# A change to a kernel

A Trainium2 kernel in raw Bass. Each change is traced through the code before it is run; then its result is given, and at the end why.

## The inputs

From the reference program:

~~~python
D_MODEL = 2048
BATCH = 1
SEQ = 256
DEPTH = 2
DEC_BATCH = 8
DEC_SEQ = 8
PAST_LEN = 2048
PAGE_SIZE = 128
N_MIXERS = 2
N_CONV_LAYERS = (DEPTH + 1) // 2
N_MLSTM_LAYERS = DEPTH // 2
CONV_WIDTH = 31
CONV_STATE = CONV_WIDTH - 1
N_HEADS = 8
DV_HEAD = D_MODEL // N_HEADS
DQK_HEAD = DV_HEAD // 2
CHUNK = 64
D_FF = -(-8 * D_MODEL // (3 * 256)) * 256
RMS_EPS = 1e-6
LN_EPS = 1e-5
kernel_name = 'hybrid_conformer_conv_mlstm_decoder_step'
_drawn_inputs = setup_inputs
def setup_inputs(seed: int = 0) -> dict:
    key = jax.random.key(seed)
    ks = iter(jax.random.split(key, 40))
    def nrm(shape, scale):
        return scale * jax.random.normal(next(ks), shape, jnp.float32)
    D = D_MODEL
    NC, NM = N_CONV_LAYERS, N_MLSTM_LAYERS
    HK = N_HEADS * DQK_HEAD
    HV = N_HEADS * DV_HEAD
    return {
        'x_prompt': nrm((BATCH, SEQ, D), 1.0),
        'x_sample': nrm((DEC_BATCH, DEC_SEQ, D), 1.0),
        'cache_conv': nrm((NC, DEC_BATCH, CONV_STATE, D), 0.5),
        'state_C': nrm((NM, DEC_BATCH, N_HEADS, DQK_HEAD, DV_HEAD), 0.3),
        'state_n': nrm((NM, DEC_BATCH, N_HEADS, DQK_HEAD), 0.3),
        'state_m': nrm((NM, DEC_BATCH, N_HEADS), 0.5),
        'conv_w_pw1': nrm((NC, D, 2 * D), D ** -0.5),
        'conv_b_pw1': nrm((NC, 2 * D), 0.02),
        'conv_w_dw': nrm((NC, CONV_WIDTH, D), CONV_WIDTH ** -0.5),
        'conv_b_dw': nrm((NC, D), 0.02),
        'conv_ln_g': 1.0 + nrm((NC, D), 0.05),
        'conv_ln_b': nrm((NC, D), 0.02),
        'conv_w_pw2': nrm((NC, D, D), D ** -0.5),
        'conv_b_pw2': nrm((NC, D), 0.02),
        'mlstm_w_q': nrm((NM, D, HK), D ** -0.5),
        'mlstm_w_k': nrm((NM, D, HK), D ** -0.5),
        'mlstm_w_v': nrm((NM, D, HV), D ** -0.5),
        'mlstm_w_o': nrm((NM, D, HV), D ** -0.5),
        'mlstm_w_i': nrm((NM, D, N_HEADS), D ** -0.5),
        'mlstm_b_i': -3.0 + nrm((NM, N_HEADS), 0.1),
        'mlstm_w_f': nrm((NM, D, N_HEADS), D ** -0.5),
        'mlstm_b_f': 3.0 + nrm((NM, N_HEADS), 0.1),
        'mlstm_g_norm': 1.0 + nrm((NM, HV), 0.05),
        'mlstm_w_out': nrm((NM, HV, D), HV ** -0.5),
        'ffn_w_gate': nrm((DEPTH, D, D_FF), D ** -0.5),
        'ffn_w_up': nrm((DEPTH, D, D_FF), D ** -0.5),
        'ffn_w_down': nrm((DEPTH, D_FF, D), D_FF ** -0.5),
        'norm_mix_pre': 1.0 + nrm((DEPTH, D), 0.05),
        'norm_mix_post': 1.0 + nrm((DEPTH, D), 0.05),
        'norm_ffn_pre': 1.0 + nrm((DEPTH, D), 0.05),
        'norm_ffn_post': 1.0 + nrm((DEPTH, D), 0.05),
    }
def setup_inputs(seed=0):
    import zlib
    import numpy as np
    out = dict(_drawn_inputs(seed))
    spreads = {}
    factors = {}
    for name, (base, spread) in spreads.items():
        noise = np.random.default_rng([zlib.crc32(name.encode()), seed]).standard_normal(out[name].shape)
        drawn = base * np.exp(spread * noise) if base else spread * noise
        out[name] = __import__('jax').numpy.asarray(drawn.astype(out[name].dtype))
    for name, factor in factors.items():
        out[name] = (out[name] * factor).astype(out[name].dtype)
    return out
~~~

## The kernel

This version passes the check below. Parts that the changes do not touch are left out, as marked.

~~~python
from contextlib import ExitStack
import concourse.bass as bass
from concourse import mybir
ALU = mybir.AluOpType
ACT = mybir.ActivationFunctionType
F32 = mybir.dt.float32
F32R = mybir.dt.float32r
P = 128
BIG = -1.0e30
AHEAD = 3
SLOTS = 4
BANKS = 4
# ... lines 13 to 23 left out
        p.unit0, p.group0, p.landed0 = unit, group, landed
# ... lines 25 to 41 left out
):
    _, TP, D = x_prompt.shape
    B, L, _ = x_sample.shape
    TS = B * L
    T = TP + TS
    C = D // P
    _, _, H, DK, DV = state_C.shape
    W = conv_w_dw.shape[1]
    TAIL = W - 1
# ... lines 51 to 67 left out
    LN_VAR = 3
# ... lines 69 to 74 left out
    with ctx:
        def sem(name):
            return ctx.enter_context(nc.semaphore(name))
# ... lines 78 to 96 left out
        branch = sb("branch", [P, C, T])
# ... lines 98 to 111 left out
        ident = sb("ident", [P, P])
        ones = sb("ones", [P, P])
        fold = sb("fold", [P, TS])
        eps = sb("eps", [P, 2])
# ... lines 116 to 118 left out
        rp = sb("rp", [P, T])
        root = sb("root", [P, T])
# ... lines 121 to 125 left out
        tA = sb("tA", [P, 2, T])
# ... lines 127 to 142 left out
        u_new = sb("u_new", [P, C, TS + TAIL], place=u_spare)
# ... lines 144 to 153 left out
        WIN, LANES, WSLOTS = TAIL + L, TP // L + B, 3
# ... lines 155 to 194 left out
        y_rows = sb("y_rows", [P, 3, D], place=here)
        table_mem = nc.dram_tensor("table_mem", [H, T + TS], F32).ap()
        PS = ctx.enter_context(nc.psum_tensor("PS", [P, 8, 512], F32))
        v_at = {}
        vec_dmas = []
        for k, (name, ap) in enumerate((("mix_pre", norm_mix_pre), ("mix_post", norm_mix_post),
# ... lines 201 to 203 left out
            vec_dmas.append((2 * C * k, 2 * C, 0, ap.rearrange("l (c p) -> (l c) p", p=P)))
        r0 = 0
        for name, ap, n in (("b_pw1", conv_b_pw1, 2 * C), ("b_dw", conv_b_dw, C), ("ln_g", conv_ln_g, C),
                            ("ln_b", conv_ln_b, C), ("b_pw2", conv_b_pw2, C), ("g_mh", mlstm_g_norm, C)):
            v_at[name] = P + r0
            vec_dmas.append((r0, n, 1, ap.rearrange("l (c p) -> (l c) p", p=P)))
# ... lines 210 to 214 left out
        raw_in = [sem(f"raw_in{s}") for s in range(SLOTS)]
        hi_done, lo_done, units_used = sem("hi_done"), sem("lo_done"), sem("units_used")
        bank_done = sem("bank_done")
        banks_read = sem("banks_read")
        x_in = [sem(f"x_in{k}") for k in range(4)]
        gain_in = sem("gain_in")
        vec_in, wdw_in, cache_in, gates_in, C0_in = (sem(n) for n in ("vec_in", "wdw_in", "cache_in", "gates_in", "C0_in"))
        consts_ready, vec_turned, vec_ready = sem("consts_ready"), sem("vec_turned"), sem("vec_ready")
        x_even, x_normed = sem("x_even"), sem("x_normed")
        x_turned, cache_turned, cache_ready = sem("x_turned"), sem("cache_turned"), sem("cache_ready")
        prep_scaled, prep_front, prep_act = sem("prep_scaled"), sem("prep_front"), sem("prep_act")
        prep_sq, prep_hi, prep_lo, prep_sum = sem("prep_sq"), sem("prep_hi"), sem("prep_lo"), sem("prep_sum")
        pair_sum = sem("pair_sum")
        stat_sum, stat_root, stat_inv, ln_step = sem("stat_sum"), sem("stat_root"), sem("stat_inv"), sem("ln_step")
        sums_clear = sem("sums_clear")
        br_out, br_sq, br_acc = sem("br_out"), sem("br_sq"), sem("br_acc")
        up_gate, up_silu, up_prod, up_hi, h_ready = (sem(n) for n in ("up_gate", "up_silu", "up_prod", "up_hi", "h_ready"))
        glu_in, glu_sig, u_laid, conv_step, conv_sq, conv_sum = (
            sem(n) for n in ("glu_in", "glu_sig", "u_laid", "conv_step", "conv_sq", "conv_sum"))
# ... lines 234 to 240 stand in the diff
            sem(n) for n in ("gate_mm", "row_dve", "row_act", "row_turned", "row_cols", "n0_turned"))
        fold_ready, qkv_read = sem("fold_ready"), sem("qkv_read")
        masks_ready, w_if_ready = sem("masks_ready"), sem("w_if_ready")
        table_out, table_in, scores, kv_turned = sem("table_out"), sem("table_in"), sem("scores"), sem("kv_turned")
        decay_in, decay_exp, qw_ready, n_placed = sem("decay_in"), sem("decay_exp"), sem("qw_ready"), sem("n_placed")
        kw_ready, kw_seq_ready, v_ready, prob_ready = sem("kw_ready"), sem("kw_seq_ready"), sem("v_ready"), sem("prob_ready")
        den_neg, den_max, den_inv, num_done, num_sq = (
            sem(n) for n in ("den_neg", "den_max", "den_inv", "num_done", "num_sq"))
        h_part, h_var, h_ln, h_rs, h_scale, h_act, h_dve, h_turned, hn_ready = (
            sem(n) for n in ("h_part", "h_var", "h_ln", "h_rs", "h_scale", "h_act", "h_dve", "h_turned", "hn_ready"))
        Cp_done, Cp_read, Cs_done, C_new, n_scaled, n_done = (
            sem(n) for n in ("Cp_done", "Cp_read", "Cs_done", "C_new", "n_scaled", "n_done"))
        o_gate = sem("o_gate")
        C_out, Cp_out, m_out, n_turned, n_copied, y_turned, y_copied, y_out, stored = (
            sem(n) for n in ("C_out", "Cp_out", "m_out", "n_turned", "n_copied", "y_turned", "y_copied", "y_out", "stored"))
# ... lines 256 to 262 left out
        def glu_read(c):
            return (banks_read if c % 2 else even_glu), c // 2 + 1
        def bank_of(group):
            return (group % 2) * BANKS
        def wait_bank(eng, p, g, m):
            if m < BANKS - 1:
                eng.wait_ge(bank_done, g * 3 + (3 * p.group0 + m + 1))
            else:
                eng.wait_ge(units_used, g * p.units + (p.unit0 + p.units))
# ... lines 272 to 366 left out
        def _(pool):
            g = nc.gpsimd
            g.memset(ident[:, :], 0.0).then_inc(consts_ready, 1)
# ... lines 370 to 373 left out
            g.memset(eps[:, 0:1], RMS_EPS).then_inc(consts_ready, 1)
            g.memset(eps[:, 1:2], LN_EPS).then_inc(consts_ready, 1)
# ... lines 376 to 386 left out
            pool.dma_start(conv_sample[0, :, 0:TAIL - L, :], cache_conv[0, :, L:TAIL, :]).then_inc(stored, 16)
# ... lines 388 to 419 left out
            pool.wait_ge(stat_root, 2)
            g.memset(accA[:, :], 0.0).then_inc(conv_sum, 1)
            g.memset(accB[:, :], 0.0).then_inc(conv_sum, 1)
            def conv_sums(c):
                pool.wait_ge(conv_sq, c + 1)
                pool.wait_ge(conv_sum, 2 * c + 2)
                g.tensor_tensor(accA[:, :], accA[:, :], branch[:, c, :], ALU.add).then_inc(conv_sum, 1)
# ... lines 427 to 430 left out
            for b in range(B):
                pool.dma_start(conv_sample[0, b, TAIL - L:TAIL, :], u_rows[b * L:(b + 1) * L, :]).then_inc(u_out, 16)
            pool.dma_start(conv_prompt[0, 0, :, :], u_rows[TS:TS + TAIL, :]).then_inc(u_out, 16)
            pool.wait_ge(prep_front, C // 2 * prep_no["qkv"] + 1)
# ... lines 435 to 505 left out
        def _(act):
            s = nc.scalar
            def split(p, quad, slot, n):
                act.wait_ge(raw_in[slot], landed(p, quad, slot))
                if not isinstance(n, int) or n >= UNSPLIT + SLOTS:
                    act.wait_ge(units_used, n - (SLOTS - 1))
                s.activation(hi[:, slot, :, :], raw[:, slot, :, :], ACT.Copy).then_inc(hi_done, 1)
            def stat(k, *pieces):
                act.wait_ge(stat_sum, k)
                for src, dst in pieces:
                    last = s.activation(dst, src, ACT.Sqrt, bias=eps[:, 0:1], scale=1.0 / D)
                    last.then_inc(stat_root, 1)
            def squares(p, local, group):
                b = bank_of(group)
                for m in range(BANKS):
                    chunk = local * BANKS + m
                    written = br_out if m < BANKS - 1 else banks_read
                    if p.name in ("pw2", "out"):
                        wait_bank(act, p, local, m)
                        if p.name == "pw2":
                            ins = s.activation(branch[:, chunk, :], PS[:, b + m, 0:T], ACT.Identity, bias=vec("b_pw2", chunk))
                        else:
                            ins = s.activation(branch[:, chunk, :], PS[:, b + m, 0:T], ACT.Copy)
                        ins.then_inc(written, 1)
                    act.wait_ge(written, out_count(p, local) + (m + 1) if m < BANKS - 1 else group + 1)
                    act.wait_ge(br_acc, acc_count(p, local, max(0, m - 1)))
                    s.activation(sq[:, 0, m % 2, :], branch[:, chunk, :], ACT.Square).then_inc(br_sq, 1)
            def last_squares(p, group):
# ... lines 534 to 536 left out
                for m in range(BANKS):
                    out = sq[:, m // 2, m % 2, :]
                    chunk = local * BANKS + m
                    if p.name in ("pw2", "out"):
                        wait_bank(act, p, local, m)
                        if p.name == "pw2":
                            ins = s.activation(out, PS[:, b + m, 0:T], ACT.Square, bias=vec("b_pw2", chunk))
                        else:
                            ins = s.activation(out, PS[:, b + m, 0:T], ACT.Square)
                    else:
                        if m < BANKS - 1:
                            act.wait_ge(br_out, out_count(p, local) + (m + 1))
                        else:
                            act.wait_ge(banks_read, group + 1)
                        ins = s.activation(out, branch[:, chunk, :], ACT.Square)
                    ins.then_inc(br_sq, 1)
            def post_root(k, group):
                act.wait_ge(stat_sum, k)
                s.activation(rp[:, :], PS[:, BANKS * (group % 2) + 3, 0:T], ACT.Abs_reciprocal_sqrt, bias=eps[:, 0:1],
                             scale=1.0 / D).then_inc(stat_root, 1)
            def plain_out(p, local, group):
                wait_bank(act, p, local, BANKS - 1)
                b = bank_of(group)
                s.activation(branch[:, bass.ds(local * BANKS, BANKS), :], PS[:, bass.ds(b, BANKS), 0:T],
                             ACT.Copy).then_inc(banks_read, 1)
            def up_first_half(e):
                act.wait_ge(up_gate, e + 1)
                s.activation(tA[:, :, :], tA[:, :, :], ACT.Silu).then_inc(up_silu, 1)
# ... lines 565 to 567 left out
            def glu_first():
                act.wait_ge(glu_in, 1)
                for i in range(2):
                    s.activation(tB[:, i, :], tB[:, i, :], ACT.Sigmoid, bias=vec("b_pw1", C + i)).then_inc(glu_sig, 1)
            def glu(c):
                act.wait_ge(*glu_read(c - 2))
                act.wait_ge(units_used, c * 4 + 4)
                s.activation(tB[:, c % 2, :], PS[:, bank_of(c // 2) + 2 * (c % 2) + 1, 0:T], ACT.Sigmoid,
                             bias=vec("b_pw1", C + c)).then_inc(glu_sig, 1)
            def lay_window(c):
# ... lines 578 to 581 left out
                past = bass.AP(tensor=u_prm, offset=c * (TAIL + TP), ap=[[C * (TAIL + TP), P], [1, WIN], [L, TP // L]])
# ... lines 583 to 585 left out
            def lay_diags():
                for i in range(2):
                    for d, j in tail_taps(i):
                        s.activation(diag(d), ident[:, :], ACT.Copy, scale=vec("w_dw", C - 2 + i + j * C)).then_inc(diag_ready, 1)
            def tail_square(i):
                act.wait_ge(tail_out, i + 1)
                s.activation(sq[:, 1, i, :], branch[:, C - 2 + i, :], ACT.Square).then_inc(conv_sq, 1)
            def conv_square(c):
# ... lines 594 to 596 left out
                s.activation(sq[:, 0, c % 2, :], branch[:, c, :], ACT.Square).then_inc(conv_sq, 1)
            def prep_square(name, j):
                if name != "pw1":
                    act.wait_ge(prep_front, C // 2 * prep_no[name] + j + 1)
# ... lines 601 to 605 left out
                s.activation(sq[:, j % 2, :, :], x[:, 2 * j:2 * j + 2, :], ACT.Square).then_inc(prep_sq, 1)
            def prep(name, j):
                q = C // 2 * prep_no[name] + j
                if name in ("pw1", "up0a", "qkv", "up1a"):
                    layer_norm = {"pw1": "mix_pre0", "up0a": "ffn_pre0", "qkv": "mix_pre1", "up1a": "ffn_pre1"}[name]
                    if name == "pw1" or j:
                        act.wait_ge(prep_front, q + 1)
                    for c in (2 * j, 2 * j + 1):
                        if name != "pw1" and c == 0:
                            act.wait_ge(first_front, posts.index(name) + 1)
                        elif name != "pw1" and c == 1:
                            last.then_inc(first_hi, 1)
                            act.wait_ge(prep_front, q + 1)
                        last = s.activation((xg0 if name == "pw1" else xh)[:, c, :], x[:, c, :], ACT.Copy,
                                            scale=vec(layer_norm, c))
                    last.then_inc(prep_hi, 1)
# ... lines 622 to 632 stand in the diff
                    last.then_inc(prep_act, 1)
                    act.wait_ge(prep_act, j + 1)
                    s.activation(xh[:, 2 * j:2 * j + 2, :], sq[:, j % 2, :, :], ACT.Copy).then_inc(prep_hi, 1)
                elif name == "out":
                    act.wait_ge(prep_front, q + 1)
                    s.activation(xh[:, 2 * j:2 * j + 2, :], hn[:, 2 * j:2 * j + 2, :], ACT.Copy).then_inc(prep_hi, 1)
            def preps(name, then=()):
                out = {j: [lambda j=j: prep(name, j)] for j in range(C // 2)}
                out[C // 2] = list(then)
                return out
            def qkv_root():
                act.wait_ge(stat_sum, 6)
                s.activation(rx[:, :], PS[:, 4, 0:T], ACT.Abs_reciprocal_sqrt, bias=eps[:, 0:1], scale=1.0 / D).then_inc(stat_root, 1)
            def stat_rx(k, group):
                b = BANKS * (group % 2)
                cut = 512 - T
                stat(k, (PS[:, b, T:512], root[:, 0:cut]), (PS[:, b + 1, T:2 * T - cut], root[:, cut:T]))
# ... lines 650 to 658 left out
            def cache_turn(j):
                act.wait_ge(cache_turned, j + 1)
                for i in range(2):
                    last = s.activation(u_smp[:, 2 * j + i, :, 0:TAIL], PS[:, 6 + j % 2, i * B * TAIL:(i + 1) * B * TAIL].rearrange(
                        "p (b t) -> p b t", b=B), ACT.Copy)
                last.then_inc(cache_ready, 1)
            def x_root():
                act.wait_ge(stat_sum, 1)
                s.activation(root[:, :], PS[:, 4, 0:T], ACT.Sqrt, bias=eps[:, 0:1], scale=1.0 / D).then_inc(stat_root, 2)
            before = {0: [lambda j=j: prep("pw1", j) for j in range(C // 2)]}
# ... lines 669 to 673 left out
            p = ph["pw2"]
# ... lines 675 to 677 left out
            for c in range(2, C):
                glu(c)
                lay_window(c)
                if c == C - 1:
                    for j in range(2):
                        split(p, 0, j, p.unit0 + j)
                conv_square(c - 2)
                if c == C - 6:
                    lay_diags()
            for b in range(B):
# ... lines 688 to 709 stand in the diff
            def ffn(l, k_stat, prev):
                a, da, b, db = (ph[f"{n}{l}{s_}"] for s_ in "ab" for n in ("up", "down"))
                before = preps(f"up{l}a")
                before[0] = [lambda: last_squares(prev, a.group0 - 1), lambda: post_root(k_stat, a.group0)] + before[0]
                window(a, 0, split, before)
                for up, down, start in ((a, da, 0), (b, db, 0)):
                    e0 = up_first[up.name]
                    def up_window(w):
                        return {0: [lambda: up_first_half(w + (e0 - 1))], 1: [lambda: up_second_half(w + (e0 - 1), w * 2 - 2)]}
                    if up is b:
                        window(b, 0, split, {0: [lambda: plain_out(da, da.groups - 1, da.group0 + da.groups - 1)]})
                    else:
                        before = {j: [lambda j=j: prep_square(f"up{l}a", 2 * j), lambda j=j: prep_square(f"up{l}a", 2 * j + 1)]
                                  for j in range(C // 4)}
                        before[C // 4] = [lambda: stat_rx(k_stat + 1, a.group0)]
# ... lines 725 to 731 left out
                    for w in range(1, down.groups):
                        f = plain_out if down is da else squares
                        window(down, w, split, {0: [lambda: f(down, w - 1, down.group0 + w - 1)]})
            act.wait_ge(u_out, 16 * (B + 1))
            ffn(0, 3, ph["pw2"])
            p = ph["qkv"]
            def row_gates():
                act.wait_ge(row_dve, 2)
                s.activation(f_abs[:, :], f_abs[:, :], ACT.Exp, scale=-1.0).then_inc(row_act, 1)
                act.wait_ge(row_act, 1)
                s.activation(f_abs[:, :], f_abs[:, :], ACT.Ln, bias=1.0).then_inc(row_act, 1)
# ... lines 743 to 747 left out
                s.activation(rows[:, T + TS:T + TS + TP], m_row[:, 0:TP], ACT.Exp, scale=-1.0)
                s.activation(spread(rows[:, T + TS + TP:T + TS + TP + P]), quarters(m_row[:, TP:T]), ACT.Exp, scale=-1.0).then_inc(row_act, 1)
# ... lines 750 to 755 left out
            def cell_squares(h):
                for i in range(3):
                    act.wait_ge(num_done, 3 * h + (i + 1))
                    last = s.activation(h_tok[:, i, :], PS[:, 4 + i, 0:DV], ACT.Square, accum_out=per_tok[:, 0, i:i + 1])
                last.then_inc(num_sq, 1)
            def cell_scale(h):
                act.wait_ge(h_var, h + 1)
                s.activation(per_tok[:, 5, :], per_tok[:, 4, :], ACT.Ln, bias=eps[:, 0:1], scale=1.0 / DV).then_inc(h_ln, 1)
                act.wait_ge(h_ln, h + 1)
                s.activation(per_tok[:, 6, :], per_tok[:, 5, :], ACT.Exp, scale=-0.5).then_inc(h_rs, 1)
                act.wait_ge(h_scale, h + 1)
                s.activation(h_tok[:, 0, :], PS[:, 4, 0:DV], ACT.Copy, scale=per_tok[:, 7, 0:1])
                s.activation(h_tok[:, 2, :], PS[:, 6, 0:DV], ACT.Copy, scale=per_tok[:, 7, 2:3]).then_inc(h_act, 1)
# ... lines 769 to 787 left out
            def o_gates(local):
                act.wait_ge(banks_read, ph["o"].group0 + local + 1)
# ... lines 790 to 811 left out
        def _(dve):
            v = nc.vector
            done = [None]
            def split(p, quad, slot, n):
                dve.wait_ge(hi_done, n + (1 - UNSPLIT))
                v.tensor_tensor(lo[:, slot, :, :], raw[:, slot, :, :], hi[:, slot, :, :].bitcast(F32),
                                ALU.subtract).then_inc(lo_done, 1)
                done[0] = n + (1 - UNSPLIT)
# ... lines 820 to 828 left out
            def add_branch(p, local, group):
                b = bank_of(group)
                for m in range(BANKS):
                    chunk = local * BANKS + m
                    wait_bank(dve, p, local, m)
                    v.tensor_tensor(branch[:, chunk, :], branch[:, chunk, :], PS[:, b + m, 0:T],
                                    ALU.add).then_inc(br_out if m < BANKS - 1 else banks_read, 1)
                add_squares(p, local)
            def last_out(p, group):
                local, b = p.groups - 1, bank_of(group)
                for m in range(BANKS):
                    chunk = local * BANKS + m
                    dve.wait_ge(br_sq, local * BANKS + (sq_no[p.name] * C + m + 1))
                    if p.name == "pw2":
                        ins = v.tensor_scalar(branch[:, chunk, :], PS[:, b + m, 0:T], vec("b_pw2", chunk), None, ALU.add)
                    else:
                        ins = v.tensor_copy(branch[:, chunk, :], PS[:, b + m, 0:T])
                    ins.then_inc(br_out if m < BANKS - 1 else banks_read, 1)
# ... lines 847 to 853 left out
            def last_add(p, group):
                local, b = p.groups - 1, bank_of(group)
                for m in range(BANKS):
                    chunk = local * BANKS + m
                    wait_bank(dve, p, local, m)
                    v.tensor_tensor(branch[:, chunk, :], branch[:, chunk, :], PS[:, b + m, 0:T],
                                    ALU.add).then_inc(br_out if m < BANKS - 1 else banks_read, 1)
                    if m >= 2:
                        add_last_square(p, m - 2)
            def post_ready(k):
                dve.wait_ge(stat_root, ROOTS[k])
# ... lines 865 to 867 left out
            def inverse(k, dst, src=None):
                dve.wait_ge(stat_root, ROOTS[k])
                v.reciprocal(dst[:, :], root[:, :]).then_inc(stat_inv, 1)
                dve.wait_ge(stat_inv, INVERSES[k])
            def up_part1(p, local):
# ... lines 873 to 875 left out
                v.tensor_tensor(tA[:, :, :], PS[:, bass.ds(b, 2), 0:T], wide(rx), ALU.mult).then_inc(up_gate, 1)
                wait_bank(dve, p, local, 3)
                v.tensor_tensor(tB[:, :, :], PS[:, bass.ds(b + 2, 2), 0:T], wide(rx), ALU.mult).then_inc(banks_read, 1)
            def up_part2(group, e):
                dve.wait_ge(up_silu, e + 1)
                dve.wait_ge(banks_read, group + 1)
                v.tensor_tensor(tB[:, :, :], tB[:, :, :], tA[:, :, :], ALU.mult).then_inc(up_prod, 1)
# ... lines 883 to 904 left out
            def conv_tap(c, j):
# ... lines 906 to 911 left out
                elif j < chains:
# ... lines 913 to 923 left out
            def tail_join():
# ... lines 925 to 927 left out
                v.tensor_tensor(branch[:, c, :], branch[:, c, :], PS[:, 0, 0:T], ALU.add).then_inc(tail_out, 1)
            def last_join():
                c = C - 1
                dve.wait_ge(conv_step, conv_done(c))
                v.tensor_tensor(branch[:, c, :], branch[:, c, :], acc[:, :], ALU.add).then_inc(tail_step, 1)
                dve.wait_ge(tail_mm, 2)
                dve.wait_ge(tail_step, 1)
                v.tensor_tensor(branch[:, c, :], branch[:, c, :], PS[:, 1, 0:T], ALU.add).then_inc(tail_out, 1)
            def less_mean(j):
                two = slice(2 * j, 2 * j + 2)
                v.tensor_tensor(branch[:, two, :], branch[:, two, :], wide(tA[:, 0, :]), ALU.subtract).then_inc(ln_step, 1)
            def prep_front_part(name, j):
                q = C // 2 * prep_no[name] + j
                two = slice(2 * j, 2 * j + 2)
                if name == "pw1":
                    for c in (2 * j, 2 * j + 1):
                        dve.wait_ge(x_turned, c + 1)
                        last = v.tensor_copy(x[:, c, :], PS[:, 4 + c % 2, 0:T])
                        last.then_inc(prep_front if c % 2 else x_even, 1)
                elif name in ("up0a", "qkv", "up1a", "end"):
                    post = {"up0a": "mix_post0", "qkv": "ffn_post0", "up1a": "mix_post1", "end": "ffn_post1"}[name]
                    k = posts.index(name)
                    for n in ((0,) if j == 0 else (1, 2) if j == 1 else (j + 1,) if j + 1 < C // 2 else ()):
                        pair = slice(2 * n, 2 * n + 2)
                        v.tensor_tensor(branch[:, pair, :], branch[:, pair, :], wide(rp), ALU.mult).then_inc(prep_scaled, 1)
                    dve.wait_ge(prep_scaled, C // 2 * k + j + 1)
                    for c in (2 * j, 2 * j + 1):
                        last = v.scalar_tensor_tensor(out=x[:, c, :], in0=branch[:, c, :], scalar=vec(post, c),
                                                      in1=x[:, c, :], op0=ALU.mult, op1=ALU.add)
                        if c == 0 and name != "end":
# ... lines 958 to 965 stand in the diff
                    if j == 0:
                        dve.wait_ge(hn_ready, H)
                    dve.wait_ge(o_gate, j // 2 + 1)
                    v.tensor_tensor(hn[:, two, :], hn[:, two, :], branch[:, two, :], ALU.mult).then_inc(prep_front, 1)
            def pair_add(name, j):
                k = C // 2 * (sq_preps.index(name) - 1) + j
                dve.wait_ge(prep_sq, k + C // 2 + 1)
                if j == 0:
                    v.tensor_copy(acc2[:, :, :], sq[:, 0, :, :]).then_inc(pair_sum, 1)
# ... lines 975 to 977 left out
            def prep_back_part(name, j):
                k = C // 2 * prep_no[name] + j
                split_pair = j == 0 and name in posts
                if not split_pair:
                    dve.wait_ge(prep_hi, k + 1)
                two = slice(2 * j, 2 * j + 2)
                if name in ("pw2", "out"):
                    src = sq[:, j % 2, :, :] if name == "pw2" else hn[:, two, :]
                    v.tensor_tensor(xl[:, two, :], src, xh[:, two, :].bitcast(F32), ALU.subtract).then_inc(prep_lo, 1)
                else:
                    pre = {"pw1": "mix_pre0", "up0a": "ffn_pre0", "qkv": "mix_pre1", "up1a": "ffn_pre1"}[name]
                    for c in (2 * j, 2 * j + 1):
                        if split_pair:
                            dve.wait_ge(*((prep_hi, k + 1) if c else (first_hi, posts.index(name) + 1)))
                        last = v.scalar_tensor_tensor(out=xl[:, c, :], in0=x[:, c, :], scalar=vec(pre, c),
                                                      in1=xh[:, c, :].bitcast(F32), op0=ALU.mult, op1=ALU.subtract)
                    last.then_inc(prep_lo, 1)
            def preps(name, first=(), then=()):
                n = C // 2
                out = {j: [lambda j=j: prep_back_part(name, j)] if name != "pw1" else [] for j in range(n)}
                if name != "pw1":
                    for j in range(n):
                        out[max(0, j - 1)].insert(0 if j == 0 else len(out[j - 1]), lambda j=j: prep_front_part(name, j))
                if name == "qkv":
                    for j in range(n):
                        out.setdefault(j + 1, []).append(lambda j=j: pair_add(name, j))
                out[0] = list(first) + out[0]
                out[n] = out.get(n, []) + list(then)
                return out
# ... lines 1007 to 1013 left out
            for j in range(C // 2):
# ... lines 1015 to 1017 left out
                prep_front_part("pw1", j)
            dve.wait_ge(vec_ready, 3)
            def zero_past():
                dve.wait_ge(x_turned, C)
                v.memset(u_prm[:, :, 0:TAIL], 0.0).then_inc(conv_step, 1)
# ... lines 1023 to 1027 left out
            window(first, 0, split, preps("pw1", then=[zero_past, lambda: inverse(1, rx), norm_x]))
            p = first
            dve.wait_ge(cache_ready, C // 2)
            glu_in_part(0, 0)
            for c in range(2):
                glu_out(c)
            for c in range(-1, C - 2):
                conv_block(c)
            conv_block(C - 2)
            tail_join()
            conv_block(C - 1)
            last_join()
# ... lines 1040 to 1061 stand in the diff
                return {0: [lambda: add_squares(p, w - 1)]}
            def looped(p, make, start=1):
                with dve.Fori(start, p.groups - 1) as w:
                    done[0] = w * p.units + (p.unit0 + AHEAD - UNSPLIT)
                    window(p, w, split, make(w))
                w = p.groups - 1
                done[0] = w * p.units + (p.unit0 + AHEAD - UNSPLIT)
                window(p, w, split, make(w))
            looped(p, lambda w: squares_window(p, w))
            def ffn(l, k_inv, prev):
                a, da, b, db = (ph[f"{n}{l}{s_}"] for s_ in "ab" for n in ("up", "down"))
                window(a, 0, split, preps(f"up{l}a", first=[lambda: last_out(prev, a.group0 - 1),
                                                           lambda: post_ready(k_inv)]))
                for up, down in ((a, da), (b, db)):
                    e0 = up_first[up.name]
                    def up_window(w):
                        group, e = w + (up.group0 - 1), w + (e0 - 1)
# ... lines 1079 to 1083 left out
                    else:
# ... lines 1085 to 1089 left out
                        before[C // 4 + 1] = [lambda: up_part2(a.group0, up_first[a.name])]
# ... lines 1091 to 1097 left out
                    for w in range(1, down.groups):
                        window(down, w, split, {} if down is da else {0: [lambda: add_branch(db, w - 1, db.group0 + w - 1)]})
            dve.wait_ge(u_out, 16 * (B + 1))
            ffn(0, 3, ph["pw2"])
            p = ph["qkv"]
            def steps():
                k = [0]
                def link(ins):
                    k[0] += 1
                    ins.then_inc(row_dve, 1)
# ... lines 1108 to 1141 left out
            def qkv_raw():
                for m, dst in enumerate((qT[:, :], kT[:, :], vT[:, 0, :], vT[:, 1, :])):
                    wait_bank(dve, ph["qkv"], 0, m)
                    v.tensor_copy(dst, PS[:, m, 0:T]).then_inc(qkv_read if m < BANKS - 1 else banks_read, 1)
            def qkv_scale():
                dve.wait_ge(qkv_read, BANKS - 1)
                dve.wait_ge(banks_read, ph["qkv"].group0 + 1)
# ... lines 1149 to 1171 left out
            def cell_top(h):
# ... lines 1173 to 1175 left out
                dve.wait_ge(banks_read, h + (ph["qkv"].group0 + 1))
# ... lines 1177 to 1252 left out
            def o_out(local, group):
# ... lines 1254 to 1256 left out
                v.tensor_tensor(branch[:, four, :], PS[:, b:b + BANKS, 0:T], wide(rx, BANKS), ALU.mult).then_inc(banks_read, 1)
# ... lines 1258 to 1275 left out
        def _(pe):
            mm, turn = nc.tensor.matmul, nc.tensor.transpose
            def unit(p, g_bank, j, slot, quad, n, rhs_hi, rhs_lo, free=None):
# ... lines 1279 to 1283 left out
                for m in range(BANKS):
# ... lines 1285 to 1288 left out
                    for kk in range(2):
                        k = 2 * j + kk
                        begin, end = k == 0, last_unit and kk == 1
                        if p is ph["pw1"]:
                            ins = mm(out, raw[:, slot, kk, cols], rhs_hi[:, k, :], start=begin, stop=end, skip_group_check=True)
# ... lines 1294 to 1296 left out
                        ins = mm(out, lo[:, slot, kk, cols], rhs_hi[:, k, :], start=False, stop=end, skip_group_check=True)
                    if last_unit and m < BANKS - 1:
                        ins.then_inc(bank_done, 1)
                ins.then_inc(units_used, 1)
            def group(p, g, before=None, single=False, rep=0):
# ... lines 1302 to 1311 left out
                elif not isinstance(g, int) or glob >= 2:
                    pe.wait_ge(banks_read, glob if single else glob - 1)
# ... lines 1314 to 1352 left out
            def keep_clock(bank, n):
                for _ in range(n):
                    sum_over_features(PS[:, bank, 0:T], ones_row[:, :], start=True, stop=True)
            def stat_post(no, g):
                out = PS[:, BANKS * (g % 2) + 3, 0:T]
                pe.wait_ge(banks_read, g - 1)
# ... lines 1359 to 1373 left out
            def x_turn(c):
                if c % 4 == 0:
                    pe.wait_ge(x_in[c // 4], 16 * 3)
                if c >= 2:
                    pe.wait_ge(prep_front if c % 2 else x_even, c // 2)
# ... lines 1379 to 1381 left out
                turn(PS[:, 4 + c % 2, TP:T], x_rows2[:, cols], ident[0:TS, 0:TS]).then_inc(x_turned, 1)
            def wdw_turn():
                pe.wait_ge(wdw_in, 16 * 4)
                for k in range(4):
                    n = min(P, n_wdw - k * P)
                    ins = turn(PS[:, 7, k * P:k * P + n], wdw_rows[0:n, k, :], ident[0:n, 0:n])
                ins.then_inc(vec_turned, 1)
            pe.wait_ge(gain_in, 16)
            turn(PS[:, 0, 0:2 * C], vrows[0:2 * C, 0, :], ident[0:2 * C, 0:2 * C]).then_inc(vec_turned, 1)
            for c in range(4):
                x_turn(c)
            def vec_turn():
                pe.wait_ge(vec_in, 16 * (len(vec_dmas) - 1))
                pe.wait_ge(gain_in, 16)
                for k in range(2):
                    ins = turn(PS[:, 6, k * P:k * P + vec_rows[k]], vrows[0:vec_rows[k], k, :], ident[0:vec_rows[k], 0:vec_rows[k]])
                ins.then_inc(vec_turned, 1)
            def cache_turn(j):
# ... lines 1400 to 1405 left out
                for i in range(2):
                    c = 2 * j + i
                    for r in range(2):
                        ins = turn(PS[:, 6 + j % 2, (2 * i + r) * half:(2 * i + r + 1) * half], cache_rows[:, r, c * P:(c + 1) * P],
                                   ident[0:half, 0:half])
                ins.then_inc(cache_turned, 1)
# ... lines 1412 to 1418 left out
            before[5].append(x_sum)
# ... lines 1420 to 1422 left out
            def chunk_group(g, first=False):
                for j in range(p.units):
                    slot, i = j % SLOTS, j // 4
                    if j % 4 == 0 and not first:
                        pe.wait_ge(banks_read if i else even_glu, g - 1)
# ... lines 1428 to 1431 left out
                    for m in range(2):
                        for kk in range(4):
                            k = 4 * (j % 4) + kk
                            out = PS[:, bank_of(g) + 2 * i + m, 0:T]
                            ins = mm(out, quads[:, kk, m * P:(m + 1) * P], xg[:, k, :], start=k == 0, stop=k == C - 1,
                                     skip_group_check=True)
                        if j == p.units - 1 and m == 0:
                            ins.then_inc(bank_done, BANKS - 1)
                    ins.then_inc(units_used, 1)
# ... lines 1441 to 1443 left out
            p = ph["pw2"]
            pe.wait_ge(banks_read, p.group0 - 1)
            pe.wait_ge(diag_ready, sum(PE_TAPS))
            def pe_taps(i):
                c = C - 2 + i
                pe.wait_ge(u_laid, c + 1)
                for d, j in tail_taps(i):
                    ins = mm(PS[:, i, 0:T], diag(d), u_win[:, c % WSLOTS, j * LANES:j * LANES + T],
                             start=j == W - PE_TAPS[i], stop=j == W - 1, skip_group_check=True)
                ins.then_inc(tail_mm, 1)
            pe_taps(0)
            pe.wait_ge(conv_sum, 2 * (C - 4) + 2)
            sum_over_features(PS[:, 2, 0:T], accA[:, :], start=True, stop=False)
            sum_over_features(PS[:, 3, 0:T], accB[:, :], start=True, stop=False)
            def block_sums(c, squares):
                sum_over_features(PS[:, 2, 0:T], branch[:, c, :], start=False, stop=False)
                pe.wait_ge(conv_sq, c + 1)
                sum_over_features(PS[:, 3, 0:T], squares, start=False, stop=False)
# ... lines 1462 to 1467 stand in the diff
            block_sums(C - 2, sq[:, 1, 0, :])
            pe.wait_ge(tail_out, 2)
# ... lines 1470 to 1482 stand in the diff
                group(p, g)
            def ffn(l, no):
                a, da, b_, db = (ph[f"{n}{l}{s_}"] for s_ in "ab" for n in ("up", "down"))
                stat_post(no, a.group0)
                group(a, 0, prep_windows(f"up{l}a"))
                group(a, 1, {C // 4 + 1: [lambda: stat_rx(f"up{l}a", a.group0)]})
                with pe.Fori(2, a.groups) as g:
                    group(a, g)
                def wait_h(up, j):
# ... lines 1492 to 1501 left out
            stat_post(1, p.group0)
            def gates(i):
                if i == 0:
                    pe.wait_ge(w_if_ready, 2)
                for q in range(4):
                    c = 4 * i + q
                    ins = mm(PS[32 * q:32 * q + 32, 6, 0:T], w_if[:, c, :], x[:, c, :], start=(i == 0), stop=(i == C // 4 - 1),
                             skip_group_check=True, tile_position=(0, 32 * q))
                if i == C // 4 - 1:
                    ins.then_inc(gate_mm, 1)
# ... lines 1512 to 1515 left out
            def turn_rows():
                pe.wait_ge(fold_ready, 2)
                pe.wait_ge(row_act, 4)
                for k0, src in ((0, c_row), (3 * H, gr_row)):
                    for t in range(3):
                        n = P if t < 2 else TS
                        turn(PS[0:n, 6, ROWS_AT + k0 + t * H:ROWS_AT + k0 + (t + 1) * H], src[:, t * P:t * P + n], ident[0:H, 0:H])
                for t in range(3):
                    at_ = T + TS + t * P
                    turn(PS[:, 6, ROWS_AT + 6 * H + B * H + t * H:ROWS_AT + 6 * H + B * H + (t + 1) * H], rows[:, at_:at_ + P], ident[0:H, 0:H])
                turn(PS[:, 6, ROWS_AT + 6 * H:ROWS_AT + 6 * H + B * H], n0_rows[:, :], ident[0:B * H, 0:B * H]).then_inc(row_turned, 1)
            def cell_top(h):
                pe.wait_ge(banks_read, h + (ph["qkv"].group0 + 1))
# ... lines 1529 to 1537 left out
                turn(PS[0:TS, 6, 0:P], kT[:, TP:T], ident[:, :]).then_inc(kv_turned, 1)
            def cell_num(h):
# ... lines 1540 to 1550 left out
                for i in range(2):
                    for q in range(B // 2):
                        ins = mm(PS[32 * q:32 * q + 32, 6, 0:DV + 1], qw_seq[:, 2 * q + i, :], C0[:, 2 * q + i, :], start=False,
                                 stop=True, skip_group_check=True, tile_position=(0, 32 * q))
                ins.then_inc(num_done, 1)
# ... lines 1556 to 1559 left out
            def state_pair(h, pair):
                for i in range(2):
                    tokens = slice(i * TS // 2, (i + 1) * TS // 2)
                    ins = mm(PS[:, 6 + i, pair % 2 * DV:(pair % 2 + 1) * DV], kw_seq[tokens, pair + B // 2 * i, :],
                             v_tok[tokens, 2, 0:DV], start=pair % 2 == 0, stop=True, skip_group_check=True)
                ins.then_inc(Cs_done, 1)
            def cell_norm(h):
                pe.wait_ge(h_act, h + 1)
                pe.wait_ge(h_dve, h + 1)
                for i in range(2):
# ... lines 1570 to 1572 left out
                    ins = mm(PS[:, 4 + i, TP:T], h_tok[:, 2, half], fold[:, :], start=True, stop=True, skip_group_check=True)
                ins.then_inc(h_turned, 1)
# ... lines 1575 to 1600 left out
            turn(PS[0:B * H + H, 7, 0:P], n_new[:, :], ident[:, :]).then_inc(n_turned, 1)
# ... lines 1602 to 1609 left out
            for k in range(C // 4):
                pe.wait_ge(prep_front, C // 2 * prep_no["end"] + 2 * k + 2)
                for t in range(3):
# ... lines 1613 to 1616 left out
                    for c in range(4):
                        ins = turn(PS[0:n, i % 8, c * P:(c + 1) * P], x[:, 4 * k + c, t * P:t * P + n], ident[:, :])
                    ins.then_inc(y_turned, 1)
# ... lines 1620 to 1624 left out
def kernel(**inputs):
# ... lines 1626 to 1638 left out
    for name in _INS:
        a = np.ascontiguousarray(inputs[name])
        arrays[f"in_{name}"] = a
        args.append(nc.dram_tensor(f"in_{name}", a.shape, mybir.dt.from_np(a.dtype), kind="ExternalInput").ap())
    for name, shape in outs:
        args.append(nc.dram_tensor(f"out_{name}", shape, F32, kind="ExternalOutput").ap())
# ... lines 1645 to 1647 left out
~~~

## The check

Each version is built for the chip and then run in the instruction-level simulator with its race detector on. The run must end, and the outputs must be finite and agree with the reference within bounds. A version can fail by a data race, a semaphore race, a deadlock, NaN or inf, wrong values, a read of memory that it has not written, or a refusal by the build. The simulator fills memory that was never written with NaN and refuses most reads of bytes that still belong to an earlier tile.

## Change 1, to the kernel above

~~~diff
--- before.py
+++ after.py
@@ -234,7 +234,7 @@
         diag_ready, even_glu, tail_mm, tail_step, tail_out = (
             sem(n) for n in ("diag_ready", "even_glu", "tail_mm", "tail_step", "tail_out"))
         first_front, first_hi = sem("first_front"), sem("first_hi")
-        mean_sum, mean_sq = sem("mean_sum"), sem("mean_sq")
+        mean_sum, mean_sq, first_scaled = sem("mean_sum"), sem("mean_sq"), sem("first_scaled")
         u_packed, u_turned, u_copied, u_out = sem("u_packed"), sem("u_turned"), sem("u_copied"), sem("u_out")
         gate_scaled, gate_joined, qkv_scaled = sem("gate_scaled"), sem("gate_joined"), sem("qkv_scaled")
         gate_mm, row_dve, row_act, row_turned, row_cols, n0_turned = (
@@ -622,11 +622,16 @@
                     if name in ("pw1", "qkv"):
                         prep_square(name, j)
                 elif name == "pw2":
-                    act.wait_ge(prep_front, q + 1)
+                    if j:
+                        act.wait_ge(prep_front, q + 1)
                     if j >= 2:
                         act.wait_ge(prep_lo, j - 1)
                     for i in range(2):
                         c = 2 * j + i
+                        if c == 0:
+                            act.wait_ge(first_scaled, 1)
+                        elif c == 1:
+                            act.wait_ge(prep_front, q + 1)
                         last = s.activation(sq[:, j % 2, i, :].rearrange("p (l t) -> p t l", t=L),
                                             branch[:, c, :].rearrange("p (t l) -> p t l", l=LANES), ACT.Silu,
                                             bias=vec("ln_b", c), scale=vec("ln_g", c))
@@ -688,22 +693,23 @@
                 s.activation(u_new[:, :, b * L:(b + 1) * L], u_smp[:, :, b, TAIL:TAIL + L], ACT.Copy)
             s.activation(u_new[:, :, TS:TS + TAIL], u_prm[:, :, TP:TP + TAIL], ACT.Copy).then_inc(u_packed, 1)
             s.activation(warm[:, 0:1], eps[:, 0:1], ACT.Abs_reciprocal_sqrt)
-            tail_square(0)
-            tail_square(1)
-            act.wait_ge(ln_step, 1)
-            s.activation(tA[:, 1, :], tA[:, 0, :], ACT.Square).then_inc(mean_sq, 1)
-            act.wait_ge(ln_step, LN_VAR)
-            s.activation(rp[:, :], root[:, :], ACT.Abs_reciprocal_sqrt, bias=eps[:, 1:2]).then_inc(stat_root, 1)
             def u_copy(k):
                 act.wait_ge(u_turned, k + 1)
                 s.activation(u_rows[:, 512 * k:512 * (k + 1)], PS[0:TS + TAIL, 4 + k, :], ACT.Copy).then_inc(u_copied, 1)
+            tail_square(0)
+            for k in range(C // 4):
+                u_copy(k)
+            tail_square(1)
+            act.wait_ge(mean_sum, 1)
+            s.activation(tA[:, 1, :], PS[:, 2, 0:T], ACT.Square, scale=1.0 / D).then_inc(mean_sq, 1)
+            act.wait_ge(ln_step, LN_VAR - 1)
+            s.activation(rp[:, :], root[:, :], ACT.Abs_reciprocal_sqrt, bias=eps[:, 1:2]).then_inc(stat_root, 1)
             def split_third():
                 act.wait_ge(tail_mm, 2)
                 split(p, 0, 2, p.unit0 + 2)
-            before = preps("pw2")
-            before[0] = before[0] + [split_third]
-            for k in range(C // 4):
-                before[k + 4] = before[k + 4] + [lambda k=k: u_copy(k)]
+            before = {0: [lambda: prep("pw2", 0), lambda: prep("pw2", 1), split_third]}
+            for j in range(1, C // 2 - 1):
+                before[j] = [lambda j=j: prep("pw2", j + 1)]
             window(p, 0, split, before)
             for w in range(1, p.groups):
                 window(p, w, split, {0: [lambda: squares(p, w - 1, w + (p.group0 - 1))]})
@@ -958,8 +964,7 @@
                             last.then_inc(first_front, 1)
                     last.then_inc(prep_front, 1)
                 elif name == "pw2":
-                    if j >= 2:
-                        less_mean(j)
+                    less_mean(j)
                     dve.wait_ge(ln_step, LN_VAR + j + 1)
                     v.tensor_tensor(branch[:, two, :], branch[:, two, :], wide(rp), ALU.mult).then_inc(prep_front, 1)
                 elif name == "out":
@@ -1040,22 +1045,22 @@
             done[0] = None
             p = ph["pw2"]
             split(p, 0, 0, p.unit0)
-            split(p, 0, 1, p.unit0 + 1)
-            dve.wait_ge(mean_sum, 1)
-            v.tensor_scalar(tA[:, 0, :], PS[:, 2, 0:T], 1.0 / D, None, ALU.mult).then_inc(ln_step, 1)
             dve.wait_ge(stat_sum, 2)
             dve.wait_ge(mean_sq, 1)
-            dve.wait_ge(ln_step, 1)
             v.scalar_tensor_tensor(out=root[:, :], in0=PS[:, 3, 0:T], scalar=1.0 / D, in1=tA[:, 1, :],
                                    op0=ALU.mult, op1=ALU.subtract).then_inc(ln_step, LN_VAR - 1)
+            v.tensor_scalar(tA[:, 0, :], PS[:, 2, 0:T], 1.0 / D, None, ALU.mult).then_inc(ln_step, 1)
+            dve.wait_ge(ln_step, LN_VAR)
             less_mean(0)
-            less_mean(1)
             dve.wait_ge(stat_root, ROOTS[2])
-            before = {0: [lambda: prep_front_part("pw2", 0), lambda: prep_front_part("pw2", 1), lambda: prep_front_part("pw2", 2),
-                          lambda: prep_back_part("pw2", 0), lambda: split(p, 0, 2, p.unit0 + 2)]}
-            for j in range(1, C // 2):
+            dve.wait_ge(ln_step, LN_VAR + 1)
+            v.tensor_tensor(branch[:, 0, :], branch[:, 0, :], rp[:, :], ALU.mult).then_inc(first_scaled, 1)
+            v.tensor_tensor(branch[:, 1, :], branch[:, 1, :], rp[:, :], ALU.mult).then_inc(prep_front, 1)
+            before = {0: [lambda: prep_front_part("pw2", 1), lambda: split(p, 0, 1, p.unit0 + 1), lambda: prep_back_part("pw2", 0),
+                          lambda: prep_front_part("pw2", 2), lambda: prep_back_part("pw2", 1), lambda: split(p, 0, 2, p.unit0 + 2)]}
+            for j in range(1, C // 2 - 1):
                 before[j] = [lambda j=j: prep_front_part("pw2", j + 2)] if j + 2 < C // 2 else []
-                before[j].append(lambda j=j: prep_back_part("pw2", j))
+                before[j].append(lambda j=j: prep_back_part("pw2", j + 1))
             before[C // 2] = [lambda: clear_acc()]
             window(p, 0, split, before)
             def squares_window(p, w):
@@ -1462,6 +1467,12 @@
             pe.wait_ge(conv_step, conv_done(C - 4))
             block_sums(C - 4, sq[:, 0, 0, :])
             pe_taps(1)
+            pe.wait_ge(banks_read, p.group0)
+            pe.wait_ge(u_packed, 1)
+            for k in range(C // 4):
+                for i in range(4):
+                    ins = turn(PS[0:TS + TAIL, 4 + k, i * P:(i + 1) * P], u_new[:, 4 * k + i, :], ident[:, :])
+                ins.then_inc(u_turned, 1)
             pe.wait_ge(conv_step, conv_done(C - 3))
             block_sums(C - 3, sq[:, 0, 1, :])
             pe.wait_ge(tail_out, 1)
@@ -1470,13 +1481,7 @@
             sum_over_features(PS[:, 2, 0:T], branch[:, C - 1, :], start=False, stop=True).then_inc(mean_sum, 1)
             pe.wait_ge(conv_sq, C)
             sum_over_features(PS[:, 3, 0:T], sq[:, 1, 1, :], start=False, stop=True).then_inc(stat_sum, 1)
-            keep_clock(1, 4)
-            pe.wait_ge(banks_read, p.group0)
-            pe.wait_ge(u_packed, 1)
-            for k in range(C // 4):
-                for i in range(4):
-                    ins = turn(PS[0:TS + TAIL, 4 + k, i * P:(i + 1) * P], u_new[:, 4 * k + i, :], ident[:, :])
-                ins.then_inc(u_turned, 1)
+            keep_clock(1, 10)
             group(p, 0, prep_windows("pw2"))
             pe.wait_ge(u_copied, C // 4)
             with pe.Fori(1, p.groups) as g:
~~~

### Trace

1. The hunks in order.
 - Semaphores: adds `first_scaled`.
 - ACT `prep("pw2", j)`: for j=0, chunk 0 waits `first_scaled`, chunk 1 waits `prep_front`.
 - ACT tail: `u_copy(0..3)` moves between `tail_square(0)` and `tail_square(1)`. The mean square reads `PS[:, 2, 0:T]` on `mean_sum`. The `ln_step` wait drops from 3 to 2. The preps run one window earlier.
 - DVE `prep_front_part`: `less_mean(j)` for every j.
 - DVE pw2 start: `root` comes before `tA[:, 0]`, pair 0 is done by hand, and the back parts run one window earlier.
 - PE: the u transposes into banks 4..7 move after `pe_taps(1)`; `keep_clock(1, 10)`.

2. Sizes: C=16, T=320, BANKS=4, LN_VAR=3. pw1 covers two chunks per group, so `bank_of(c // 2)` runs over groups 0..7 and pw2's `group0` is 8, banks 0..3.

3. `first_scaled`: one increment, on `branch[:, 0, :] * rp`, and one wait, `act.wait_ge(first_scaled, 1)`. Pair 0 still raises `prep_front` once, on the chunk 1 multiply. With base 8 that gives 9 for pair 0 and 10 for pair 1. The ACT waits `q + 1` are 9 at c==1 and 10 at j=1. ACT may read chunk 0 while DVE writes chunk 1; the bytes are disjoint. The counts agree.

4. ACT order. Does the early `u_copy` close a cycle? ACT reaches `tail_square(0)` after `u_packed`, and that increment sits behind `conv_square(13)`, which needs DVE conv work. `tail_square(0)` waits `tail_out` 1, from `tail_join`, which adds bank 0 written by `pe_taps(0)`. `u_copy(k)` waits `u_turned` k+1. PE reaches the transposes after `block_sums(12)` and `pe_taps(1)`, waiting `banks_read` 8 and `u_packed` 1. `banks_read` 8 is the chunk 15 GLU read on DVE, ahead of that chunk's convolution. None of these waits on `u_copy`. PE then goes on to `block_sums(13)`, `tail_out` 1, `block_sums(14)`, which needs `conv_sq` 15 from `tail_square(0)`, issued before the copies. `last_join` needs `tail_mm` 2, raised before the transposes. `tail_square(1)` gives `conv_sq` 16 for the last sum. No cycle.

5. Banks 4..7. Could a GLU read still touch them? `pe.wait_ge(banks_read, p.group0)` is the count 8 reached by chunk 15. Chunk 14's DVE read precedes it in the strict FIFO, and the ACT sigmoid reads precede the DVE products that consume them. Transpose k writes bank 4+k, whose copy starts only after `u_turned` k+1, while PE is on another bank. The PSUM page of the Trainium skill makes two engines on one bank and quadrant an error; here they differ. Group 1 of pw2 still follows `pe.wait_ge(u_copied, C // 4)`. Clean.

6. `u_new` and `u_rows`. `u_new` is written by ACT before `u_packed`, and PE waits on that. `u_rows` is written at an earlier time than before. Does its storage overlap something the chunk 15 convolution still reads on DVE? Its allocation, among lines 127 to 142, is left out. The order obtained is: after all ACT `lay_window` reads and `u_packed`, after both `pe_taps`, and after `tail_join`. An overlay on `u_prm`, `u_smp` or the diagonals would be covered; one on `u_win` or `acc` would not. No printed line places it there. This remains a residual doubt.

7. The mean square. ACT waits `mean_sum` 1, raised by PE's last matmul into bank 2, and writes `tA[:, 1, :]` from bank 2 with scale 1/D, the same value as the square of the mean. ScalarE may read PSUM, and the scale is an immediate. PE is then on bank 3, later bank 1 for `keep_clock`. DVE's bank 2 read follows `dve.wait_ge(mean_sq, 1)`, so ACT is done with that bank. Earlier DVE users of `tA` lie ahead of `last_join`, which PE awaited through `tail_out` 2.

8. The `ln_step` counts. `root` adds LN_VAR-1 = 2, giving 2. `tA[:, 0]` adds 1, giving 3. `less_mean(0)` gives 4, `less_mean(1)` gives 5, up to 11. ACT waits `LN_VAR - 1` = 2: only the `root` write can bring the value there first, as DVE issues it first and is FIFO. The old order gave 1 then 3, so the swapped sequence is consistent with the new wait. DVE waits 3 before `less_mean(0)` reads `tA[:, 0]`, and 4 before the multiply. `prep_front_part` waits `LN_VAR + j + 1`, 5 for j=1. The VectorE page of the Trainium skill warns that same-engine read-after-write needs a wait; each has one. `rp` is guarded by `ROOTS[2]`, and the number of `stat_root` increments is unchanged.

9. Operands: `root` has one PSUM input (bank 3) and one SBUF input, within the one-PSUM-input limit. The chunk multiplies are SBUF only and `[P, T]` on both sides.

10. `sq` reuse. `prep 0` writes `sq[:, 0]` and `prep 1` writes `sq[:, 1]`, where `tail_square` wrote. PE read those before `stat_sum` 2, which DVE awaited before `first_scaled`. Ordered.

11. The pipeline by hand. DVE before[0]: front 1, split unit 1, back 0, front 2, back 1, split unit 2. ACT before[0]: prep 0, prep 1, third split. Back 0 needs prep 0, whose fronts are done; prep 1 needs front 1, which precedes back 0; back 1 needs prep 1. ACT split units 0 and 1 back in the GLU loop at c==15, so DVE's split 1 is met. Split 2 needs `tail_mm` 2, already raised. No stall.
 Window 1: ACT prep 2 needs front 2 and `prep_lo` 1 (back 0), both done; DVE runs front 3, back 2. Window 4: ACT prep 5 needs front 5, issued by DVE in window 3, and `prep_lo` 4 (back 3), issued in window 2. Window 6: prep 7 needs front 7 (window 5) and `prep_lo` 6 (back 5, window 4); DVE runs back 7. All of fronts 1..7 and backs 0..7 occur once.
 Splits run AHEAD=3. ACT's unit j+3 needs unit j-1 used, hence preps up to j-1, which are finished. No deadlock. Missing key 7 matches sparse dictionaries such as `{0: ...}` elsewhere.

12. PE group 0 reuses banks 2 and 3. Its first matmul reads `xh`, produced by prep 0 after `prep_front` 9, which follows DVE's reads of both banks. The body of `prep_windows` is left out and its call is unchanged. `keep_clock(1, 10)` writes bank 1 after `tail_out` 2, so `last_join` has finished reading it; PE's own group 0 writes follow in program order.

13. After the block: ACT `squares` in window 1 overwrites `sq[:, 0]` only after group 0's banks are done, and PE's last unit needs the pair 7 low parts. The Pool output DMA reads `u_rows` after the copies, which only come earlier; its wait lies in lines 427 to 430, left out.

14. Weighing: waits, counts and bank orders close. The riskiest new access is the early `u_copy`. Its source banks close by `pe.wait_ge(banks_read, p.group0)` and `u_turned`; its destination storage is unprinted and is the one route to a race. The forecast is a pass.

Verdict before the run: it passes the check (chance of passing: 77 in 100).

### Result

The version passed the check. It also gave the right result on a Trainium2 chip.

## Why change 1 passed

A near version failed with a data race:

~~~text
PsumBankConflict: PSUM bank conflict (core 0): Activation READ(PS) and the earlier DVE READ(PS) both use PSUM bank 2, partitions 0-31, and nothing orders them: the earlier instruction is DVE instruction #542 and engine Activation is only synchronized with DVE instructions through #540.
Prior Instruction I-5784 : DVE TensorScalarPtr wait:S[mean_sum]>=1 out=[dt.float32@tA_77_set:[[640, 128], [1, 320]]] in=[dt.float32@PS_set+1024:[[4096, 128], [1, 320]], 0.00048828125] op0=AluOpType.mult reverse0=False op1=AluOpType.bypass reverse1=False apply_transpose=False is_tensor_scalar_addr=False is_scalar_tensor_tensor=False is_tensor_tensor_scan=False negate_second_output=False  update:S[ln_step]++1
[cut]
~~~

From that version to this one:

~~~diff
--- before.py
+++ after.py
@@ -703,5 +703,5 @@
             act.wait_ge(mean_sum, 1)
             s.activation(tA[:, 1, :], PS[:, 2, 0:T], ACT.Square, scale=1.0 / D).then_inc(mean_sq, 1)
-            act.wait_ge(ln_step, LN_VAR)
+            act.wait_ge(ln_step, LN_VAR - 1)
             s.activation(rp[:, :], root[:, :], ACT.Abs_reciprocal_sqrt, bias=eps[:, 1:2]).then_inc(stat_root, 1)
             def split_third():
@@ -1046,10 +1046,10 @@
             p = ph["pw2"]
             split(p, 0, 0, p.unit0)
-            dve.wait_ge(mean_sum, 1)
-            v.tensor_scalar(tA[:, 0, :], PS[:, 2, 0:T], 1.0 / D, None, ALU.mult).then_inc(ln_step, 1)
             dve.wait_ge(stat_sum, 2)
             dve.wait_ge(mean_sq, 1)
             v.scalar_tensor_tensor(out=root[:, :], in0=PS[:, 3, 0:T], scalar=1.0 / D, in1=tA[:, 1, :],
                                    op0=ALU.mult, op1=ALU.subtract).then_inc(ln_step, LN_VAR - 1)
+            v.tensor_scalar(tA[:, 0, :], PS[:, 2, 0:T], 1.0 / D, None, ALU.mult).then_inc(ln_step, 1)
+            dve.wait_ge(ln_step, LN_VAR)
             less_mean(0)
             dve.wait_ge(stat_root, ROOTS[2])
~~~

The easiest place to break is PSUM bank 2. Both `s.activation(tA[:, 1, :], PS[:, 2, 0:T], ACT.Square, scale=1.0 / D)` and DVE's `v.tensor_scalar(tA[:, 0, :], PS[:, 2, 0:T], ...)` read it.

In the near version the DVE read waited only `mean_sum` 1, the same increment that released the ACT read, so nothing ordered them. The message names this pair: `Activation READ(PS)` against DVE #542, I-5784, with ACT synchronized only through #540.

Here the DVE read stands after `dve.wait_ge(mean_sq, 1)`, which the ACT square raises on completion. The `root` instruction between them reads bank 3.

The move also renumbers `ln_step`: `root` brings it to 2 and the mean to 3. `act.wait_ge(ln_step, LN_VAR - 1)` therefore still covers the `root` write, and `dve.wait_ge(ln_step, LN_VAR)` covers `tA[:, 0, :]` before `less_mean(0)`.

The deciding rule is that two engines may not access one bank and quadrant unordered, two reads included. The message reports a breach of it and the PSUM page of the Trainium skill states it. In the kernel before the change, ACT squared `tA[:, 0, :]` in SBUF after `ln_step` 1, so only DVE read bank 2 there. The chip result was also right.

The trace in hindsight. The forecast was right. Step 7 decided it: `mean_sq` orders the DVE read of bank 2 after the ACT read, exactly the pair of the near version's message. Step 8's counts recompute as 2, 3, 4, 5, up to 11. Step 14 ranked the early `u_copy` as the riskiest access; the bank 2 pair had already been closed by step 7. Step 6's doubt over `u_rows` storage rested on left-out allocation lines; the pass shows no fault there. Step 3's base of 8, step 4's claim about `conv_square(13)`, step 7's earlier `tA` users, step 12's `prep_windows` and step 13's Pool wait also leaned on lines left out.

To carry over. When a change makes a second engine read a PSUM bank directly, check that one engine's read waits on the other's completion; a shared wait on the producer does not order two reads. When instructions that raise one semaphore are swapped, recount every wait on it.
